# A change to a kernel

A Trainium2 kernel in raw Bass. Each change is traced through the code before it is run; then its result is given, and at the end why.

## The inputs

From the reference program:

~~~python
D_MODEL = 1024
BATCH = 1
SEQ = 1024
DEPTH = 2
DEC_BATCH = 1
DEC_SEQ = 32
PAST_LEN = 512
CHUNK = 64
N_MIXERS = 2
N_ATT = (DEPTH + N_MIXERS - 1) // N_MIXERS
N_REC = DEPTH // N_MIXERS
EPS = 1e-6
N_HEADS = 8
ATT_WIDTH = D_MODEL
HEAD_DIM = ATT_WIDTH // N_HEADS
N_KV_HEADS = 2
GROUP = N_HEADS // N_KV_HEADS
KV_WIDTH = N_KV_HEADS * HEAD_DIM
IDX_HEADS = 8
IDX_DIM = 128
MAX_SELECT = 256
QBLK = 128
ROPE_THETA = 10000.0
ATT_SCALE = HEAD_DIM ** -0.5
IDX_SCALE = (IDX_HEADS * IDX_DIM) ** -0.5
ATT_IN = 2 * ATT_WIDTH + 2 * KV_WIDTH + IDX_HEADS * IDX_DIM + IDX_DIM + IDX_HEADS
REC_HEADS = 8
REC_DK = 128
REC_DV = D_MODEL // REC_HEADS
REC_KW = REC_HEADS * REC_DK
REC_WIDTH = REC_HEADS * REC_DV
REC_IN = 2 * REC_KW + 2 * REC_WIDTH
kernel_name = 'dsa_hgrn2_streaming_step'
_drawn_inputs = setup_inputs
def setup_inputs(seed: int = 0) -> dict:
    key = jax.random.key(seed)
    ks = jax.random.split(key, 14)
    nrm = lambda kk, shape, scale: jax.random.normal(kk, shape, jnp.float32) * scale
    return {
        'x_prompt': nrm(ks[0], (BATCH, SEQ, D_MODEL), 1.0),
        'x_sample': nrm(ks[1], (DEC_BATCH, DEC_SEQ, D_MODEL), 1.0),
        'cache_k': nrm(ks[2], (N_ATT, DEC_BATCH, PAST_LEN, N_KV_HEADS, HEAD_DIM), 1.0),
        'cache_v': nrm(ks[3], (N_ATT, DEC_BATCH, PAST_LEN, N_KV_HEADS, HEAD_DIM), 1.0),
        'cache_kidx': nrm(ks[4], (N_ATT, DEC_BATCH, PAST_LEN, IDX_DIM), 1.0),
        'state_rec': nrm(ks[5], (N_REC, DEC_BATCH, REC_HEADS, REC_DK, REC_DV), 0.3),
        'norm_w': 1.0 + nrm(ks[6], (DEPTH, D_MODEL), 0.02),
        'final_norm_w': 1.0 + nrm(ks[7], (D_MODEL,), 0.02),
        'att_w_in': nrm(ks[8], (N_ATT, D_MODEL, ATT_IN), D_MODEL ** -0.5),
        'att_w_out': nrm(ks[9], (N_ATT, ATT_WIDTH, D_MODEL), ATT_WIDTH ** -0.5),
        'rec_w_in': nrm(ks[10], (N_REC, D_MODEL, REC_IN), D_MODEL ** -0.5),
        'rec_w_out': nrm(ks[11], (N_REC, REC_WIDTH, D_MODEL), REC_WIDTH ** -0.5),
        'rec_gnorm_w': 1.0 + nrm(ks[12], (N_REC, REC_HEADS, REC_DV), 0.02),
        'rec_lb_logits': nrm(ks[13], (N_REC, REC_KW), 0.5),
    }
def setup_inputs(seed=0):
    import zlib
    import numpy as np
    out = dict(_drawn_inputs(seed))
    spreads = {}
    factors = {'state_rec': 7.621, 'final_norm_w': 2.863, 'rec_gnorm_w': 5.538}
    for name, (base, spread) in spreads.items():
        noise = np.random.default_rng([zlib.crc32(name.encode()), seed]).standard_normal(out[name].shape)
        drawn = base * np.exp(spread * noise) if base else spread * noise
        out[name] = __import__('jax').numpy.asarray(drawn.astype(out[name].dtype))
    for name, factor in factors.items():
        out[name] = (out[name] * factor).astype(out[name].dtype)
    return out
~~~

## The kernel

This version passes the check below. Parts that the changes do not touch are left out, as marked.

~~~python
from contextlib import ExitStack
import numpy as np
import concourse.bass as bass
from concourse import mybir
ALU = mybir.AluOpType
ACT = mybir.ActivationFunctionType
AX = mybir.AxisListType
F32 = mybir.dt.float32
F32R = mybir.dt.float32r
BF16 = mybir.dt.bfloat16
U32 = mybir.dt.uint32
U8 = mybir.dt.uint8
# ... lines 13 to 15 left out
SEQ, DEC, PAST = 1024, 32, 512
# ... lines 17 to 21 left out
HEADS, KVH, GROUP, HD = 8, 2, 4, 128
# ... lines 23 to 34 left out
for _i in range(HEADS):
    TILES += [Q0 + P * _i, Z0 + P * _i]
RH, DK, DV = 8, 128, 128
REC_Q, REC_F, REC_V, REC_Z = range(4)
REC_TILES = [(_part, _head) for _head in range(RH) for _part in (REC_F, REC_Q, REC_V, REC_Z)]
# ... lines 40 to 42 left out
def rows(t):
    return DEC if t == SAMPLE else P
def span(t):
    return slice(t * P, t * P + rows(t))
def keys(t):
    return KEYS_S if t == SAMPLE else P * (t + 1)
class Space:
    def __init__(self, nc, start):
        self.nc, self.at = nc, start
# ... lines 52 to 57 left out
def build(nc, io):
    with ExitStack() as ctx:
        def sem(name):
            return ctx.enter_context(nc.semaphore(name))
# ... lines 62 to 70 left out
        S = dict(io=io, sem=sem, ps=ps, wide=wide, ident=ident, columns=columns, half=half, stats=stats,
                 lo_at=lo_at, third_at=third_at, rest_at=rest_at)
# ... lines 73 to 84 left out
        S["q_dram"] = nc.dram_tensor("q_rotated", (HEADS, HD, T), F32, kind="Internal").ap()
        S["h_dram"] = nc.dram_tensor("residual", (T, D), F32, kind="Internal").ap()
        S["g_dram"] = nc.dram_tensor("gated", (RH, DV, T), F32, kind="Internal").ap()
# ... lines 88 to 93 left out
        S["score"] = space("score", [P, sum(keys(t) for t in range(2, NT))])
        S["open"] = space("open_mask", [P, 3 * P])
        v_at = space.at - (3 * P + sum(keys(t) for t in range(2, NT)) - PAST // P * 384) * 4
# ... lines 97 to 102 left out
        S["q_first"] = Space(nc, space.at)("q_first", [P, 2, HEADS, P])
# ... lines 104 to 125 left out
def split_normed(dve, S, layer, bank, g, t, tr_ready, count, hi_done, lo_done, act_hi_done=None):
# ... lines 127 to 133 left out
    else:
        own = count if layer else t + 1
        dve.tensor_tensor(hi, x, w.unsqueeze(2).to_broadcast([P, 4, r]), ALU.mult).then_inc(hi_done, 1)
        dve.wait_ge(hi_done, own)
    for k in range(4):
        last = dve.scalar_tensor_tensor(S["hn_lo"][:, 4 * g + k, span(t)], x[:, k], w[:, k:k + 1],
                                        hi[:, k].bitcast(F32), ALU.mult, ALU.subtract)
# ... lines 141 to 150 left out
def out_weights_lo(engine, S, c):
    (ks, cols), n = weight_pieces()[c], c // 2
    engine.wait_ge(S["wo_hi_done"], c + 1)
    engine.tensor_tensor(S["wo_lo"][:, ks, cols], S["wo_raw"][:, ks, cols], S["wo_hi"][n][:, ks, :].bitcast(F32),
                         ALU.subtract).then_inc(S["wo_lo_done"], 1)
# ... lines 156 to 171 left out
def norm_stats_pool(pool, stats, half, t, squares_ready, count, pool_order, rstd_ready):
    r = rows(t)
    pool.wait_ge(squares_ready, count)
    pool.tensor_scalar(stats[0:r, 1, t:t + 1], stats[0:r, 0, t:t + 1], 1.0 / D, EPS, ALU.mult,
# ... lines 176 to 214 left out
def input_norm(nc, S):
    io, sem, ps, wide = S["io"], S["sem"], S["ps"], S["wide"]
# ... lines 217 to 300 left out
    def vector(dve):
        def scale(t):
# ... lines 303 to 306 left out
            dve.scalar_tensor_tensor(xn[0:r, t % 2, :], xin[0:r, t % 3, :], stats[0:r, 2, t:t + 1],
                                     norm_w[0:r], ALU.mult, ALU.mult).then_inc(xn_ready, 1)
# ... lines 309 to 355 left out
def attention_project(nc, S):
    io, sem, ps, wide, hn = S["io"], S["sem"], S["ps"], S["wide"], (S["hn_hi"], S["hn_lo"])
# ... lines 358 to 363 left out
    at, off = {}, 0
    for t in itiles:
        at[t] = off
        off += keys(t)
    units = []
    for c, col in enumerate(tiles):
        if col == K0 + P:
            for t in itiles:
                for piece in range((keys(t) + 511) // 512):
# ... lines 373 to 380 left out
    N = len(units)
    dves = [u[0] == "rope" for u in units]
    n_act = list(range(N + 1))
    n_dve = [sum(dves[:i]) for i in range(N + 1)]
    n_rope = [sum(u[0] in ("rope", "q") for u in units[:i]) for i in range(N + 1)]
    n_q = [sum(u[0] == "q" for u in units[:i]) for i in range(N + 1)]
    n_score = [sum(u[0] == "score" for u in units[:i]) for i in range(N + 1)]
    first_score = next(i for i, u in enumerate(units) if u[0] == "score")
    last_of_tile = {u[1]: i for i, u in enumerate(units) if u[0] != "score"}
    after = {}
# ... lines 391 to 409 left out
    act_read, dve_read = sem("act_read"), sem("dve_read")
    sin_done, cos_done, rope_done, ki_s_done = sem("sin_done"), sem("cos_done"), sem("rope_done"), sem("ki_s_done")
    scored, order = sem("scored"), sem("select_order")
# ... lines 413 to 425 left out
    if True:
        def sync(sp):
# ... lines 428 to 460 left out
            for stored_q in q_stored:
                sp.wait_ge(stored_q, 16 * n_q[N] // 2)
# ... lines 463 to 466 left out
        S["units_read"], S["ropes_read"], S["k_rows_out"] = (act_read, n_act[N]), (dve_read, n_dve[N]), k_out
        def tensor(pe):
# ... lines 469 to 486 left out
            for i, (kind, c, part, target) in enumerate(units):
# ... lines 488 to 491 left out
                if i >= 4:
                    if n_act[i - 3]:
                        pe.wait_ge(act_read, n_act[i - 3])
                    if n_dve[i - 3]:
                        pe.wait_ge(dve_read, n_dve[i - 3])
# ... lines 497 to 503 left out
                else:
                    t, n = target, keys(target)
# ... lines 506 to 514 left out
        def scalar(act):
# ... lines 516 to 525 left out
            def count_signs(step):
                act.wait_ge(proposed, step + 1)
                for i in SIGNED:
                    t = itiles[i]
                    act.activation(signs[0:rows(t), 0:keys(t)], score[0:rows(t), at[t]:at[t] + keys(t)], ACT.Sign,
# ... lines 531 to 534 left out
            for i, (kind, c, part, target) in enumerate(units):
# ... lines 536 to 554 left out
                else:
                    s, r, n = n_score[i], rows(target), keys(target)
# ... lines 557 to 568 left out
        def gpsimd(pool):
# ... lines 570 to 575 left out
            def add_sine():
                if pending:
# ... lines 578 to 580 left out
                    else:
                        pool.wait_ge(dve_read, n_dve[i + 1])
# ... lines 583 to 585 left out
            for i, (kind, c, part, target) in enumerate(units):
# ... lines 587 to 593 left out
                pool.tensor_tensor(swapped[:, r % 3, :], swapped[:, r % 3, :],
                                   sin[:, part * CW:(part + 1) * CW], ALU.mult).then_inc(sin_done, 1)
                if kind == "q":
                    pool.tensor_tensor(rotated(i), rotated(i), cos[:, part * CW:(part + 1) * CW],
                                       ALU.mult).then_inc(cos_done, 1)
# ... lines 599 to 608 left out
        def vector(dve):
            n_order = 0
            def step(instruction):
                nonlocal n_order
                n_order += 1
                instruction.then_inc(order, 1)
            def link(instruction):
                step(instruction)
                dve.wait_ge(order, n_order)
            def tile(i, t):
                return score[0:rows(t), at[t]:at[t] + keys(t)]
            def close(t):
                if t != SAMPLE:
                    step(dve.memset(score[0:BLK, at[t] + keys(t) - BLK:at[t] + keys(t)], FAR))
            def flat(j):
                return sel[:, j, :]
            def begin():
# ... lines 626 to 631 left out
                dve.wait_ge(order, n_order)
                for i, t in enumerate(itiles):
                    count(i, t, 0.0, ALU.is_ge, NI)
                dve.wait_ge(order, n_order)
            def turn():
                link(dve.tensor_tensor(flat(0), counts[:, NI:2 * NI], limits[:, 0, :], ALU.is_ge))
                step(dve.tensor_scalar(flat(1), flat(0), 2.0, -1.0, ALU.mult, ALU.add))
                link(dve.tensor_tensor(flat(2), flat(0), limits[:, 2, :], ALU.mult))
                link(dve.tensor_tensor(flat(2), flat(2), limits[:, 1, :], ALU.add))
                for i, t in enumerate(itiles):
                    step(dve.tensor_scalar(sel[:, 3, i:i + 1], flat(2)[:, i:i + 1], -2.0 if i in SIGNED else -1.0,
                                           keys(t) + 1.0, ALU.mult, ALU.add))
                for i, t in enumerate(itiles):
                    r = rows(t)
                    step(dve.tensor_scalar(tile(i, t), tile(i, t), sel[0:r, 1, i:i + 1], None, ALU.mult))
                dve.wait_ge(order, n_order)
                for t in itiles:
                    close(t)
                dve.wait_ge(order, n_order)
            def count(i, t, bound, op, first):
                r = rows(t)
                dve.wait_ge(order, n_order - (i > 0))
                step(dve.tensor_scalar(marks[0:r, i % 2, 0:keys(t)], tile(i, t), bound, 0.0, op, ALU.add,
                                       accum_out=counts[0:r, first + i:first + i + 1]))
            def search(n):
# ... lines 657 to 660 left out
                def decide():
                    dve.wait_ge(order, n_order)
# ... lines 663 to 670 left out
            def next_float():
                found, up = bits[:, BITS % 2, :], bits[:, (BITS + 1) % 2, :]
                link(dve.tensor_scalar(up, found, 0x7F800000, None, ALU.bitwise_and))
                link(dve.tensor_scalar(up.bitcast(F32), up.bitcast(F32), 2.0 ** -23, None, ALU.mult))
# ... lines 675 to 679 left out
                dve.wait_ge(order, n_order)
# ... lines 681 to 684 left out
                dve.wait_ge(order, n_order)
                link(dve.copy_predicated(found, bits[:, 2, :], up))
            dve.wait_ge(const_in, 48)
            work = [begin, turn]
            begun = False
            for i, (kind, c, part, target) in enumerate(units):
                if kind == "rope":
                    dve.wait_ge(act_read, n_act[i + 1])
                    dst = rotated(i)
                    dve.tensor_tensor(dst, ps[i % 4][:, 0:CW], cos[:, part * CW:(part + 1) * CW],
                                      ALU.mult).then_inc(dve_read, 1)
                elif kind == "score":
                    s, r, n, h = n_score[i], rows(target), keys(target), c
                    size = n if n <= 512 else n // 2
                    dst = score[0:r, at[target] + part * size:at[target] + (part + 1) * size]
                    if s == 0:
                        dve.wait_ge(v_read, NT)
                        dve.wait_ge(cache_tr, 3)
                    dve.wait_ge(act_read, n_act[i + 1])
                    if h == 0:
                        dve.tensor_scalar(dst, relu[0:r, s % 2, 0:size], wi[0:r, target, h:h + 1], None,
                                          ALU.mult).then_inc(scored, 1)
                    else:
                        dve.wait_ge(scored, s)
                        dve.scalar_tensor_tensor(dst, relu[0:r, s % 2, 0:size], wi[0:r, target, h:h + 1], dst,
                                                 ALU.mult, ALU.add).then_inc(scored, 1)
                if kind != "score" and n_score[i] == n_score[N]:
                    if not begun:
                        begun = True
                        dve.wait_ge(scored, n_score[i])
                    if kind == "rope" and work:
                        work.pop(0)()
            for n in range(BITS):
                search(n)
            next_float()
    return dict(sync=sync, tensor=tensor, scalar=scalar, gpsimd=gpsimd, vector=vector)
def attention(nc, S):
    sem, ps, wide, pT, q_dram = S["sem"], S["ps"], S["wide"], S["pT"], S["q_dram"]
    gT, kT, v, ident = S["gT"], S["kT"], S["v"], S["ident"]
    kTs, cv, score, opened = S["kTs"], S["cv"], S["score"], S["open"]
    items = [(t, h) for t in range(NT) for h in range(HEADS)]
    N, LAG, RING = len(items), 4, 5
    masks, off = {0: opened[:, 0:P], 1: opened[:, P:3 * P]}, 0
    for t in range(2, NT):
        masks[t] = score[0:rows(t), off:off + keys(t)]
        off += keys(t)
    def banks(i):
        n = (keys(items[i][0]) + P - 1) // P
        return [(a, min(4, n - a)) for a in range(0, n, 4)]
    first_bank = [sum(len(banks(j)) for j in range(i)) for i in range(N + 1)]
    def key_rows(t, j):
# ... lines 736 to 743 stand in the diff
    w_out = S["io"]["att_w_out"][0].rearrange("(k p) c -> p k c", p=P)
    space = Space(nc, S["lo_at"])
    probs = space("probs", [P, RING, SEQ])
    low = space("low", [P, 3, N])
    q_next = space("q_tile", [P, 2, HEADS, P])
    q_in_first = [sem("q_in_first0"), sem("q_in_first1")]
    def queries(t):
        return (S["q_first"] if t < 2 else q_next)[:, t % 2]
    def wait_queries(engine, t):
        if t < 2:
            engine.wait_ge(q_in_first[t], 16)
        else:
            engine.wait_ge(q_in[t % 2], 16 * (t // 2))
    if True:
        def sync(sp):
            for t in range(NT):
                if t == 2:
                    sp.wait_ge(logits_ready, 1)
                elif t >= 4:
                    sp.wait_ge(logits_ready, HEADS * (t - 1))
                sp.dma_start(queries(t)[:, :, 0:rows(t)],
                             q_dram[:, :, span(t)].rearrange("h p t -> p h t")).then_inc(
                                 q_in_first[t] if t < 2 else q_in[t % 2], 16)
                if t == 3:
                    sp.wait_ge(logits_ready, 2 * HEADS)
                    for ks, cols in weight_pieces():
                        sp.dma_start(S["wo_raw"][:, ks, cols], w_out[:, ks, cols]).then_inc(wo_in, 16)
            S["rows_stored"](sp)
# ... lines 772 to 780 stand in the diff
                n = keys(t)
                if t == SAMPLE:
                    pe.wait_ge(keys_done, 1)
                if i >= 2:
                    pe.wait_ge(logits_read, i - 1)
                if h == 0:
                    wait_queries(pe, t)
                src = kTs if t == SAMPLE else kT
                for a in range(0, n, 512):
                    e = min(n, a + 512)
                    last = pe.matmul(logits[0:rows(t), i % 2, a:e], queries(t)[:, h, 0:rows(t)],
                                     src[:, h // GROUP, a:e], start=True, stop=True)
                last.then_inc(logits_ready, 1)
            def transpose(i):
                t, h = items[i]
                r = rows(t)
                pe.wait_ge(probs_ready, i + 1)
                for u, (a, n) in enumerate(banks(i), first_bank[i]):
                    if u >= 2:
                        pe.wait_ge(pT_out, u - 1)
                    for j in range(a, a + n):
                        kr = key_rows(t, j)
                        last = pe.transpose(ps[u % 2][0:kr, (j - a) * P:(j - a) * P + r],
                                            probs[0:r, i % RING, j * P:j * P + kr], ident[0:r, 0:r])
                    last.then_inc(pT_ready, 1)
            def mix(g, quarter):
                t, h = items[4 * g]
                kv, r = h // GROUP, rows(t)
                if quarter == 0:
                    pe.wait_ge(pT_out, first_bank[4 * g + 4])
                    if g >= 2:
                        pe.wait_ge(gated, g - 1)
                n = (keys(t) + P - 1) // P
                for j in range((n * quarter + 3) // 4, (n * (quarter + 1) + 3) // 4):
                    kr = key_rows(t, j)
                    src = cv[:, j] if t == SAMPLE and j < PAST // P else v[0:kr, SAMPLE if t == SAMPLE else j]
                    last = pe.matmul(ps[2 + g % 2][:, 0:4 * r].rearrange("p (g q) -> p g q", g=4),
                                     src[:, kv * HD:(kv + 1) * HD], pT[0:kr, g % 2, j, :, 0:r],
                                     start=j == 0, stop=j == n - 1)
                    if j == n - 1:
                        last.then_inc(mixed, 1)
            pe.wait_ge(S["k_rows_out"], NT)
            pe.wait_ge(S["cache_out"], 3)
            for i in range(N + LAG + 4):
                if i == LAG:
                    pe.wait_ge(*S["units_read"])
                    pe.wait_ge(*S["ropes_read"])
                if i < N:
                    multiply(i)
                if 0 <= i - LAG < N:
                    transpose(i - LAG)
                if i >= LAG + 4:
                    mix((i - LAG - 4) // 4, (i - LAG) % 4)
        def vector(dve):
            n_order = 0
            def link(instruction):
                nonlocal n_order
                n_order += 1
                instruction.then_inc(order, 1)
                dve.wait_ge(order, n_order)
            def marking(t):
                i, r, n, x = t - 2, rows(t), keys(t), masks[t]
                sign, bound, left = (sel[0:r, j, i:i + 1] for j in (1, 3, 4))
                above, on, rank = marks[0:r, 0, 0:n], marks[0:r, 1, 0:n], ranks[0:r, 0:n]
                def start():
                    link(dve.tensor_tensor(bound, bits[0:r, 1, i:i + 1].bitcast(F32), sign, ALU.mult))
                    link(dve.tensor_scalar(x, x, sign, None, ALU.mult))
                    if t != SAMPLE:
                        link(dve.memset(x[0:BLK, n - BLK:n], FAR))
                return [
                    start,
                    lambda: link(dve.tensor_scalar(above, x, bound, 0.0, ALU.is_gt, ALU.add,
                                                   accum_out=counts[0:r, i:i + 1])),
                    lambda: link(dve.tensor_scalar(on, x, bound, None, ALU.is_equal)),
                    lambda: link(dve.tensor_tensor(left, limits[0:r, 0, i:i + 1], counts[0:r, i:i + 1], ALU.subtract)),
                    lambda: link(dve.tensor_tensor_scan(rank, on, on, 0.0, ALU.add, ALU.max)),
                    lambda: link(dve.scalar_tensor_tensor(rank, rank, left, on, ALU.is_le, ALU.mult)),
                    lambda: link(dve.scalar_tensor_tensor(rank, rank, 1.0, above, ALU.subtract, ALU.add)),
                    lambda: link(dve.tensor_scalar(x, rank, OFF, None, ALU.mult)),
                ]
            def shift(i):
                t, h = items[i]
                r, n = rows(t), keys(t)
                dve.wait_ge(logits_ready, i + 1)
                if i >= RING:
                    dve.wait_ge(pT_ready, first_bank[i - RING + 1])
# ... lines 867 to 880 stand in the diff
                dve.tensor_tensor(gT[:, h:h + 4, span(t)],
                                  ps[2 + g % 2][:, 0:4 * rows(t)].rearrange("p (g q) -> p g q", g=4),
                                  gT[:, h:h + 4, span(t)], ALU.mult).then_inc(gated, 1)
            dve.wait_ge(S["open_done"], 3)
            dve.wait_ge(*S["units_read"])
            S["rows_stored"](dve)
            for i in range(N + 12):
                if i < N:
                    t, h = items[i]
                    if h == 0 and 2 <= t + 1 < NT:
                        steps = marking(t + 1)
                    shift(i)
# ... lines 893 to 899 stand in the diff
            for i in range(N + LAG):
                if i < N:
                    t, h = items[i]
                    r, n = rows(t), keys(t)
                    act.wait_ge(logits_read, i + 1)
                    act.activation(probs[0:r, i % RING, 0:n], probs[0:r, i % RING, 0:n], ACT.Exp, scale=-1.0,
                                   bias=low[0:r, 0, i:i + 1], accum_out=low[0:r, 1, i:i + 1]).then_inc(exp_done, 1)
                if i >= LAG:
                    t, h = items[i - LAG]
                    g = (i - LAG) // 4
                    if g >= 2 and h % 4 == 0:
                        act.wait_ge(mixed, g - 1)
                    for u, (a, m) in enumerate(banks(i - LAG), first_bank[i - LAG]):
                        kr = key_rows(t, a)
                        act.wait_ge(pT_ready, u + 1)
                        act.copy(pT[0:kr, g % 2, a:a + m, h % 4, 0:rows(t)],
                                 ps[u % 2][0:kr, :].rearrange("p (j q) -> p j q", j=4)[:, 0:m, 0:rows(t)]
                                 ).then_inc(pT_out, 1)
                if i in (6 * HEADS, 7 * HEADS):
                    act.wait_ge(wo_in, 64)
                    out_weights_hi(act, S, i // HEADS - 6)
    return dict(sync=sync, tensor=tensor, scalar=scalar, gpsimd=gpsimd, vector=vector)
def out_and_recur(nc, S):
    first, later = attention_out(nc, S), recurrence(nc, S)
    with nc.Block() as block:
        @block.sync
        def _(sp):
            first["sync"](sp)
            later["sync"](sp)
        @block.tensor
        def _(pe):
            first["tensor"](pe)
            later["tensor"](pe)
        @block.scalar
        def _(act):
            first["scalar"](act)
            later["scalar"](act)
        @block.gpsimd
        def _(pool):
            first["gpsimd"](pool)
            later["gpsimd"](pool)
        @block.vector
        def _(dve):
            first["vector"](dve)
            later["vector"](dve)
def attention_out(nc, S):
    io, sem, ps, wide = S["io"], S["sem"], S["ps"], S["wide"]
    stats, half, gT, ident = S["stats"], S["half"], S["gT"], S["ident"]
    w_lo_done, x_in = S["wo_lo_done"], [sem("x2_in0"), sem("x2_in1")]
    g_hi_done, g_lo_done, shifted = sem("g_hi_done"), sem("g_lo_done"), sem("sample_rows")
    out_ready, h_ready, squares_ready = sem("out_ready"), sem("h_ready"), sem("sq1")
    mean_ready, rstd_ready, hn_scaled = sem("mean1"), sem("rstd1"), sem("hn_scaled")
# ... lines 952 to 954 left out
    space.at = S["wo_at"] + KT * D * 4
# ... lines 956 to 965 left out
    if True:
# ... lines 967 to 1001 left out
        def vector(dve):
# ... lines 1003 to 1010 left out
            for c in range(2, 4):
                out_weights_lo(dve, S, c)
            for t in range(NT):
# ... lines 1014 to 1033 left out
                dve.tensor_scalar(hn[0:r, :], h[0:r, t % 2, :], stats[0:r, 2, t:t + 1], None,
                                  ALU.mult).then_inc(hn_scaled, 1)
# ... lines 1036 to 1073 left out
    part, head = REC_TILES[c]
# ... lines 1075 to 1084 left out
def recurrence(nc, S):
    io, sem, ps, wide, hn = S["io"], S["sem"], S["ps"], S["wide"], (S["hn_hi"], S["hn_lo"])
    g_dram, ident, columns, half = S["g_dram"], S["ident"], S["columns"], S["half"]
    SLOTS = REC_SLOTS
    PER_HEAD = 12
    products, at = [], {}
    def plan(kind, head, g, level=None):
        at[kind, head, g, level] = len(products)
# ... lines 1093 to 1097 left out
    for p in range(RH):
        for g in range(3):
            plan("v_T", p, g)
        if p:
            for g in range(3):
                plan("out_T", p - 1, g)
        for g in range(3):
            plan("k_T", p, g)
# ... lines 1106 to 1112 left out
    for g in range(3):
        plan("out_T", RH - 1, g)
    by_act = [u[0] in ("k_T", "v_T", "out") for u in products]
    n_act = [sum(by_act[:i]) for i in range(len(products) + 1)]
    n_dve = [i - n for i, n in enumerate(n_act)]
    def states_done(head):
        return n_dve[at["state", head, 2, None] + 1]
# ... lines 1120 to 1126 left out
    STORED = RH - 2
    const_in, lb_exp, lb_done = sem("rec_const_in"), sem("lb_exp"), sem("lb_done")
    acc_ready, acc_read = sem("racc_ready"), sem("racc_read")
    product_ready, act_read, dve_read = sem("product_ready"), sem("pact_read"), sem("pdve_read")
    diff_ready, exp_done = sem("diff_ready"), sem("decay_done")
# ... lines 1132 to 1136 left out
    order = sem("rec_order")
# ... lines 1138 to 1149 left out
    kbT = space("k_to_end_rows", [P, NT, DK])
# ... lines 1151 to 1161 left out
    bound = space("bound", [P, 6, RH])
# ... lines 1163 to 1178 left out
    if True:
        def sync(sp):
# ... lines 1181 to 1189 left out
            sp.wait_ge(acc_ready, RH * PER_HEAD)
# ... lines 1191 to 1195 left out
        def tensor(pe):
            def project(i):
                c, part = divmod(i, 3)
                if i >= 4:
                    pe.wait_ge(acc_read, i - 3)
                elif i >= 2:
                    pe.wait_ge(S["out_read"], 2 * SAMPLE - 3 + i)
                else:
                    pe.wait_ge(S["sample_read"], i + 1)
                if i < 3:
                    pe.wait_ge(S["hn_lo1"], 2 * (((part + 1) * CW + P - 1) // P))
                if part == 0:
                    pe.wait_ge(lo_done, c + 1)
                last = product(pe, ps[i % 4][:, 0:CW], [lambda n, x=x: x[:, c % SLOTS, n, :] for x in w],
                               [lambda n, x=x: x[:, n, part * CW:(part + 1) * CW] for x in hn])
                last.then_inc(acc_ready, 1)
            def multiply(kind, head, g, level=None):
                i = at[kind, head, g, level]
                if i >= 4:
                    if n_act[i - 3]:
                        pe.wait_ge(act_read, n_act[i - 3])
                    if n_dve[i - 3]:
                        pe.wait_ge(dve_read, n_dve[i - 3])
                tokens, cs, r = group(g)
                slot = head % 2
                for j, c in enumerate(range(cs.start, cs.stop)):
                    out = wide[0:r, i % 4, j * P:(j + 1) * P]
                    at_c = slice(c * P, c * P + r)
                    if kind == "k_T":
                        if j == 0 and g == 0:
                            pe.wait_ge(k_scaled, 8 * head + 1)
                        last = pe.transpose(out, kb[:, at_c], ident[:])
                    elif kind == "v_T":
                        if j == 0 and g == 0:
                            pe.wait_ge(acc_read, head * PER_HEAD + 9)
                        last = pe.transpose(out, vT[:, at_c], ident[:])
                    elif kind == "state":
                        if j == 0:
                            pe.wait_ge(act_read, n_act[max(at["k_T", head, g, None], at["v_T", head, g, None]) + 1])
                        last = pe.matmul(wide[:, i % 4, j * P:(j + 1) * P], kbT[0:r, c, :], v[0:r, slot, c, :],
                                         start=True, stop=True)
                    elif kind == "pairs":
                        if j == 0:
                            pe.wait_ge(q_scaled, 8 * head + 2 + level)
                            pe.wait_ge(k_scaled, 8 * head + 2 + level)
                        left, right = (k[:, slot, at_c], q[:, slot, at_c]) if level == LEVELS else (
                            levels[:, level, at_c], levels[:, level, at_c])
                        last = pe.matmul(out[:, 0:r], left, right, start=True, stop=True)
                    elif kind == "out":
                        if j == 0 and g == 0:
                            pe.wait_ge(q_scaled, 8 * head + 1)
                            pe.wait_ge(dve_read, states_done(head))
                        if j == 0:
                            pe.wait_ge(dve_read, n_dve[at["pairs", head, g, LEVELS - 1] + 1])
                        last = pe.matmul(out, pairs[0:r, c, 0:r], v[0:r, slot, c, :], start=True, stop=c == 0)
                        if c:
                            state = s0[:, slot, :] if g == 2 else states[:, c - 1, :]
                            last = pe.matmul(out, qb[:, at_c], state, start=False, stop=True)
                    else:
                        if j == 0 and g == 0:
                            pe.wait_ge(out_done, 2 * (head + 1))
                        last = pe.transpose(wide[:, i % 4, j * P:j * P + r], o[0:r, c, :], ident[0:r, 0:r])
                last.then_inc(product_ready, 1)
            project(0)
            project(1)
            S["turn_sample"](pe)
            project(2)
            for p in range(RH):
# ... lines 1264 to 1280 stand in the diff
                for level in [LEVELS] + list(range(LEVELS)):
                    for g in pair_groups(level):
                        multiply("pairs", p, g, level)
                for g in range(3):
                    multiply("out", p, g)
            for g in range(3):
                multiply("out_T", RH - 1, g)
        def scalar(act):
            def read_projection(i):
                head, j = divmod(i, PER_HEAD)
                slot, (part, third) = head % 2, divmod(j, 3)
                function = (ACT.Sigmoid, ACT.Silu, ACT.Copy, ACT.Silu)[part]
                dst = (k[:, slot], q[:, slot], vT, zT[:, slot])[part]
                act.wait_ge(acc_ready, i + 1)
                act.activation(dst[:, third * CW:(third + 1) * CW], ps[i % 4][:, 0:CW], function).then_inc(acc_read, 1)
            def read_product(kind, head, g, dst):
                i = at[kind, head, g, None]
                tokens, cs, r = group(g)
                n = cs.stop - cs.start
                act.wait_ge(product_ready, i + 1)
                src = wide[0:r, i % 4, :].rearrange("p (c x) -> p c x", x=P)[:, 0:n]
                act.copy(dst[0:r, cs, :], src).then_inc(act_read, 1)
            act.wait_ge(lb_done, 1)
            act.activation(bound[:, 1, :], bound[:, 0, :], ACT.Exp).then_inc(lb_exp, 1)
            def forget_gate(head):
# ... lines 1306 to 1312 stand in the diff
            def decay(head, j):
                x = qb[:] if j == 0 else kb[:] if j == 1 else (
                    levels[:, j - 2, 0:SEQ if j - 2 < LEVELS and P >> (j - 1) >= DEC else T])
                act.wait_ge(diff_ready, 9 * head + 1 + j)
                act.activation(x, b[:, 0:T] if j == 0 else x, ACT.Exp).then_inc(exp_done, 1)
            def split(c):
                if SLOTS <= c < len(REC_TILES):
                    rec_weights_hi(act, S, c)
            def final_weights_hi(c):
                ks, cols = weight_pieces()[c]
                act.wait_ge(wf_in[c], 16)
                act.copy(S["wf_hi"][:, ks, cols], S["wf_raw"][:, ks, cols]).then_inc(wf_hi_done, 1)
            forget_gate(0)
            split(SLOTS)
            for p in range(RH):
                u = p * PER_HEAD
                if p >= 2:
                    act.wait_ge(q_scaled, 8 * (p - 1))
                for j in range(3, 6):
                    read_projection(u + j)
                split(4 * p + 1 + SLOTS)
                for j in range(5):
                    decay(p, j)
                if p:
                    act.wait_ge(product_ready, at["v_T", p - 1, 2, None] + 1)
                if p == 0:
                    wait_h_stored(act)
                for j in range(6, 9):
                    read_projection(u + j)
# ... lines 1342 to 1360 stand in the diff
                    read_product("out", p, g, o)
            final_weights_hi(3)
        def gpsimd(pool):
            def split(c):
                if SLOTS <= c < len(REC_TILES):
                    rec_weights_lo(pool, S, c)
            def keep(head):
                pool.wait_ge(g_ready, head + 1)
                pool.tensor_scalar(k[:, head % 2, :], k[:, head % 2, :], -1.0, 1.0, ALU.mult, ALU.add).then_inc(k_ready, 1)
            def store_gated(head):
                pool.wait_ge(dve_read, n_dve[at["out_T", head, 2, None] + 1])
                pool.dma_start(g_dram[head], gT[:]).then_inc(g_stored, 16)
            keep(0)
            split(SLOTS)
            for head in range(RH):
                slot = head % 2
                if head >= 2:
                    pool.wait_ge(product_ready, at["out", head - 2, 2, None] + 1)
                    pool.wait_ge(dve_read, states_done(head - 2))
                pool.dma_start(s0[:, slot, :], io["state_rec"][0, 0, head]).then_inc(s0_in[slot], 16)
                split(4 * head + 1 + SLOTS)
                pool.wait_ge(k_ready, head + 1)
                pool.wait_ge(exp_done, 9 * head + 2)
                pool.tensor_tensor(kb[:], kb[:], k[:, slot, :], ALU.mult).then_inc(k_scaled, 1)
                for level in range(LEVELS):
                    if level == 3:
                        split(4 * head + 2 + SLOTS)
                    m = P >> (level + 1)
                    x = level_view(levels[:, level], m)[:, :, 0, :]
                    pool.wait_ge(exp_done, 9 * head + 3 + level)
                    pool.tensor_tensor(x, x, level_view(k[:, slot], m)[:, :, 0, :],
                                       ALU.mult).then_inc(k_scaled, 1)
                pool.wait_ge(exp_done, 9 * head + 9)
                pool.wait_ge(k_scaled, 8 * head + 7)
                x = level_view(k[:, slot], 1)[:, :, 1, :]
                pool.tensor_tensor(x, x, level_view(levels[:, LEVELS], 1)[:, :, 0, :],
                                   ALU.mult).then_inc(k_scaled, 1)
                split(4 * head + 3 + SLOTS)
                if 1 <= head <= STORED:
                    store_gated(head - 1)
                if head + 1 < RH:
                    keep(head + 1)
                    split(4 * head + 4 + SLOTS)
                else:
                    for c in range(2):
                        final_weights_lo(pool, c)
                for c in range(2):
                    cs, r = ((slice(0, SAMPLE), P), (slice(SAMPLE, NT), DEC))[c]
                    pool.wait_ge(act_read, n_act[at["out", head, 1 + c, None] + 1])
                    pool.tensor_tensor(squares[0:r, cs], o[0:r, cs], o[0:r, cs], ALU.mult).then_inc(squares_done, 1)
                pool.wait_ge(sums_done, 2 * head + 2)
                pool.tensor_scalar(sums[:, 1, :], sums[:, 0, :], 1.0 / DV, EPS, ALU.mult, ALU.add).then_inc(mean_done, 1)
# ... lines 1413 to 1415 left out
                pool.wait_ge(dve_read, states_done(head))
# ... lines 1417 to 1419 left out
            for stored in state_stored:
                pool.wait_ge(stored, 32 * (RH // 2))
        def vector(dve):
            n_order = 0
            def link(instruction):
                nonlocal n_order
                n_order += 1
                instruction.then_inc(order, 1)
                dve.wait_ge(order, n_order)
# ... lines 1429 to 1434 left out
            link(dve.reciprocal(bound[:, 2, :], bound[:, 1, :]))
            link(dve.tensor_tensor(bound[:, 3, :], bound[:, 1, :], bound[:, 2, :], ALU.mult))
            link(dve.tensor_tensor(bound[:, 4, :], bound[:, 3, :], bound[:, 3, :], ALU.subtract))
            link(dve.tensor_scalar(bound[:, 5, :], bound[:, 4, :], -1.0, 1.0, ALU.mult, ALU.add))
            dve.wait_ge(const_in, 32)
            link(dve.tensor_copy(masks[:].rearrange("p l t -> p (l t)"), wide_masks))
            def gate_out(head):
                if head >= STORED:
                    dve.wait_ge(acc_ready, RH * PER_HEAD)
                for g in range(3):
                    i = at["out_T", head, g, None]
# ... lines 1446 to 1449 left out
                    dve.scalar_tensor_tensor(gT[:, tokens] if head < STORED else S["gT"][:, head, tokens],
                                             wide[:, i % 4, 0:(cs.stop - cs.start) * r], columns[:, 3, head:head + 1],
                                             zT[:, head % 2, tokens], ALU.mult, ALU.mult).then_inc(dve_read, 1)
            def differences(head):
# ... lines 1454 to 1457 left out
                dve.tensor_tensor_scan(b[:, 0:T], reset[:], logs[:], 0.0, ALU.mult, ALU.add).then_inc(diff_ready, 1)
# ... lines 1459 to 1477 left out
            def scale_queries(head):
                slot = head % 2
                dve.wait_ge(exp_done, 9 * head + 1)
                link(dve.tensor_copy(decay_end[:, 0:SAMPLE], qb[:, P - 1:SEQ:P]))
                link(dve.tensor_copy(decay_end[:, SAMPLE:NT], qb[:, T - 1:T]))
                dve.tensor_tensor(qb[:], qb[:], q[:, slot, :], ALU.mult).then_inc(q_scaled, 1)
                for level in range(LEVELS):
                    m = P >> (level + 1)
                    x = level_view(levels[:, level], m)[:, :, 1, :]
                    dve.wait_ge(exp_done, 9 * head + 3 + level)
                    dve.tensor_tensor(x, x, level_view(q[:, slot], m)[:, :, 1, :], ALU.mult).then_inc(q_scaled, 1)
                dve.wait_ge(exp_done, 9 * head + 9)
                dve.wait_ge(q_scaled, 8 * head + 7)
                x = level_view(q[:, slot], 1)[:, :, 1, :]
                dve.tensor_tensor(x, x, level_view(levels[:, LEVELS], 1)[:, :, 1, :], ALU.mult).then_inc(q_scaled, 1)
            def forget(head):
                dve.wait_ge(acc_read, head * PER_HEAD + 3)
                dve.tensor_scalar(k[:, head % 2, :], k[:, head % 2, :], bound[:, 5, head:head + 1], bound[:, 4, head:head + 1], ALU.mult,
# ... lines 1496 to 1498 left out
            def carry(head):
# ... lines 1500 to 1504 left out
                for g in range(3):
# ... lines 1506 to 1508 left out
                    for j, c in enumerate(range(cs.start, cs.stop)):
# ... lines 1510 to 1519 left out
                        last = dve.scalar_tensor_tensor(new, old, decay_end[:, c:c + 1], part, ALU.mult, ALU.add)
                        if c == cs.stop - 1:
                            last.then_inc(dve_read, 1)
                            dve.wait_ge(dve_read, n_dve[i + 1])
                        else:
                            link(last)
            def select_pairs(head):
                for g in range(3):
# ... lines 1528 to 1532 left out
                    dve.tensor_tensor(pairs[0:r, cs, 0:r], part, twos[0:r, 0:r].unsqueeze(1).to_broadcast([r, n, r]),
                                      ALU.mult).then_inc(dve_read, 1)
                before = {g: at["pairs", head, g, LEVELS] for g in range(3)}
                for level in range(LEVELS):
                    for g in pair_groups(level):
# ... lines 1538 to 1546 left out
                        dve.wait_ge(dve_read, n_dve[before[g] + 1])
                        dve.copy_predicated(dst, mask.unsqueeze(1).to_broadcast([r, n, blocks, m]), part).then_inc(dve_read, 1)
# ... lines 1549 to 1554 left out
            def norm(head):
                dve.wait_ge(rstd_done, head + 1)
                for c, (cs, r) in enumerate(sets):
                    n = cs.stop - cs.start
                    x = o[0:r, cs]
                    dve.tensor_tensor(x, x, sums[0:r, 2, cs].unsqueeze(2).to_broadcast([r, n, DV]),
                                      ALU.mult).then_inc(out_done, 1)
            forget(0)
            for p in range(RH):
# ... lines 1564 to 1567 left out
                if p + 1 < RH:
# ... lines 1569 to 1572 left out
            norm_sums(RH - 1)
            norm(RH - 1)
            final_weights_lo(dve, 3)
            gate_out(RH - 1)
    return dict(sync=sync, tensor=tensor, scalar=scalar, gpsimd=gpsimd, vector=vector)
def final_out(nc, S):
    io, sem, ps = S["io"], S["sem"], S["ps"]
# ... lines 1580 to 1593 left out
    with nc.Block() as block:
# ... lines 1595 to 1618 left out
        def _(dve):
# ... lines 1620 to 1624 left out
            for t in range(NT):
# ... lines 1626 to 1644 left out
                dve.scalar_tensor_tensor(y[0:r, t % 2, :], h[0:r, t % 2, :], stats[0:r, 2, t:t + 1], fw[0:r, :],
                                         ALU.mult, ALU.mult).then_inc(y_ready, 1)
# ... lines 1647 to 1675 left out
OUTPUTS = [("y_prompt", (1, SEQ, D)), ("y_sample", (1, DEC, D)), ("k_prompt", (1, 1, SEQ, KVH, HD)),
           ("v_prompt", (1, 1, SEQ, KVH, HD)), ("kidx_prompt", (1, 1, SEQ, 128)),
           ("state_rec_prompt", (1, 1, RH, DK, DV)), ("k_sample", (1, 1, DEC, KVH, HD)),
           ("v_sample", (1, 1, DEC, KVH, HD)), ("kidx_sample", (1, 1, DEC, 128)),
           ("state_rec_sample", (1, 1, RH, DK, DV))]
# ... lines 1681 to 1699 left out
def kernel(**inputs):
# ... lines 1701 to 1706 left out
    for name, a in given.items():
# ... lines 1708 to 1714 left out
~~~

## The check

Each version is built for the chip and then run in the instruction-level simulator with its race detector on. The run must end, and the outputs must be finite and agree with the reference within bounds. A version can fail by a data race, a semaphore race, a deadlock, NaN or inf, wrong values, a read of memory that it has not written, or a refusal by the build. The simulator fills memory that was never written with NaN and refuses most reads of bytes that still belong to an earlier tile.

## Change 1, to the kernel above

~~~diff
--- before.py
+++ after.py
@@ -736,8 +736,8 @@
         return DEC if t == SAMPLE and j == PAST // P else P
     keys_done = sem("sample_keys_done")
     logits_ready, logits_read, exp_done = sem("logits_ready"), sem("logits_read"), sem("exp_done")
-    inv_done, probs_ready, pT_ready, pT_out = sem("inv_done"), sem("probs_ready"), sem("pT_ready"), sem("pT_out")
-    mixed, gated, order = sem("mixed"), sem("gated"), sem("mark_order")
+    probs_ready, pT_ready, pT_out = sem("probs_ready"), sem("pT_ready"), sem("pT_out")
+    mixed, gated, order, inv_done = sem("mixed"), sem("gated"), sem("mark_order"), sem("inv_done")
     counts, limits, sel, bits, marks, ranks = (S[n] for n in ("counts", "limits", "sel", "bits", "marks", "ranks"))
     logits = wide[:].rearrange("p (s b) c -> p s (b c)", s=2)
     q_in, wo_in = [sem("q_in0"), sem("q_in1")], sem("wo_in")
@@ -772,9 +772,15 @@
             sp.wait_ge(S["v_stored"], 32)
             sp.wait_ge(wo_in, 64)
         def gpsimd(pool):
+            def divide(i):
+                t, h = items[i]
+                r, n = rows(t), keys(t)
+                pool.wait_ge(inv_done, i + 1)
+                pool.tensor_scalar(probs[0:r, i % RING, 0:n], probs[0:r, i % RING, 0:n], low[0:r, 2, i:i + 1], None,
+                                   ALU.mult).then_inc(probs_ready, 1)
             pool.tensor_copy(kTs[:, :, PAST:], kT[:, :, SEQ:T]).then_inc(keys_done, 1)
-            for c in range(2):
-                out_weights_lo(pool, S, c)
+            for i in range(N):
+                divide(i)
         def tensor(pe):
             def multiply(i):
                 t, h = items[i]
@@ -867,14 +873,6 @@
                 dve.tensor_tensor_reduce(out=probs[0:r, i % RING, 0:n], in0=logits[0:r, i % 2, 0:n],
                                          in1=masks[t], scale=-ATT_SCALE, scalar=3.0e38, op0=ALU.add,
                                          op1=ALU.min, accum_out=low[0:r, 0, i:i + 1]).then_inc(logits_read, 1)
-            def divide(i):
-                t, h = items[i]
-                r, n = rows(t), keys(t)
-                dve.wait_ge(exp_done, i + 1)
-                dve.reciprocal(low[0:r, 2, i:i + 1], low[0:r, 1, i:i + 1]).then_inc(inv_done, 1)
-                dve.wait_ge(inv_done, i + 1)
-                dve.tensor_scalar(probs[0:r, i % RING, 0:n], probs[0:r, i % RING, 0:n], low[0:r, 2, i:i + 1], None,
-                                  ALU.mult).then_inc(probs_ready, 1)
             def gate(g):
                 t, h = items[4 * g]
                 dve.wait_ge(mixed, g + 1)
@@ -893,7 +891,11 @@
                     if 2 <= t + 1 < NT:
                         steps.pop(0)()
                 if 2 <= i <= N + 1:
-                    divide(i - 2)
+                    t, h = items[i - 2]
+                    dve.wait_ge(exp_done, i - 1)
+                    dve.reciprocal(low[0:rows(t), 2, i - 2:i - 1], low[0:rows(t), 1, i - 2:i - 1]).then_inc(inv_done, 1)
+                if i in (6 * HEADS + 4, 7 * HEADS + 4):
+                    out_weights_lo(dve, S, i // HEADS - 6)
                 if i >= 12 and i % 4 == 0:
                     gate((i - 12) // 4)
         def scalar(act):
@@ -1264,17 +1266,20 @@
                 u = p * PER_HEAD
                 for j in range(3, 9):
                     project(u + j)
+                project(u + 9)
                 for g in range(3):
                     multiply("v_T", p, g)
-                for j in range(9, 12):
+                for j in range(10, 12):
                     project(u + j)
                 if p:
                     for g in range(3):
                         multiply("out_T", p - 1, g)
+                if p + 1 < RH:
+                    project(u + PER_HEAD)
                 for g in range(3):
                     multiply("k_T", p, g)
                 if p + 1 < RH:
-                    for j in range(3):
+                    for j in range(1, 3):
                         project(u + PER_HEAD + j)
                 for g in range(3):
                     multiply("state", p, g)
@@ -1306,7 +1311,11 @@
                 if head >= 2:
                     act.wait_ge(product_ready, at["pairs", head - 2, 1, LEVELS] + 1)
                     act.wait_ge(k_scaled, 8 * (head - 1))
-                for j in range(3):
+                read_projection(head * PER_HEAD)
+                if head:
+                    for g in range(3):
+                        read_product("k_T", head - 1, g, kbT)
+                for j in range(1, 3):
                     read_projection(head * PER_HEAD + j)
                 act.wait_ge(g_ready, head + 1)
                 act.activation(logs[:], logs[:], ACT.Ln).then_inc(log_done, 1)
@@ -1342,19 +1351,20 @@
                 split(4 * p + 2 + SLOTS)
                 for j in range(5, 9):
                     decay(p, j)
+                if p >= 2:
+                    act.wait_ge(dve_read, n_dve[at["out_T", p - 2, 2, None] + 1])
+                read_projection(u + 9)
                 for g in range(3):
                     read_product("v_T", p, g, v[:, p % 2])
-                if p >= 2:
-                    act.wait_ge(dve_read, n_dve[at["out_T", p - 2, 2, None] + 1])
-                for j in range(9, 12):
+                for j in range(10, 12):
                     read_projection(u + j)
                 split(4 * p + 3 + SLOTS)
-                for g in range(3):
-                    read_product("k_T", p, g, kbT)
                 if p + 1 < RH:
                     forget_gate(p + 1)
                     split(4 * p + 4 + SLOTS)
                 else:
+                    for g in range(3):
+                        read_product("k_T", p, g, kbT)
                     for c in range(3):
                         final_weights_hi(c)
                 for g in range(3):
~~~

### Trace

1. Hunks in order.
 - Semaphores: `inv_done` is created later in the list; the set of names is unchanged.
 - Attention `gpsimd`: gains `divide(i)` for 72 items (`inv_done`, `probs`, `low`, `probs_ready`) and loses `out_weights_lo` for c = 0, 1.
 - Attention `vector`: `divide` is removed. The loop keeps the reciprocal (`exp_done`, `inv_done`) and gains `out_weights_lo(dve, S, 0)` at i = 52 and c = 1 at i = 60.
 - Recurrence `tensor`: `project(u + 9)` moves before `v_T`, and `project(u + PER_HEAD)` before `k_T`.
 - `forget_gate`: the `k_T` read of head-1 goes between projection reads 0 and 1.
 - Act loop: the `out_T` wait and read u+9 go before the `v_T` reads. The `k_T` read leaves the loop except for p = 7.

2. Operands of Pool `divide`. `probs` and `low` are `Space` tensors in SBUF at `lo_at`; no PSUM is touched, so the Trainium skill's page "PSUM — Partial Sum Buffer" does not forbid it. The scalar is a [r, 1] fp32 slice in the same partitions. In-place elementwise work keeps each core on its own 16 partitions. Pool already runs `tensor_scalar` elsewhere, with immediates; nothing printed forbids a pointer scalar.

3. Who orders Pool's read? Act's `Exp` writes `probs` and `low[...,1,...]` and increments `exp_done`. The DVE has `dve.wait_ge(exp_done, i - 1)` for item i-2, so item 0 waits 1 at i = 2, item 35 waits 36 at i = 37, and item 71 waits 72 at i = 73. The reciprocal then increments `inv_done`, and Pool waits `inv_done` i+1. The chain Act, DVE, Pool is complete for both `probs` and `low[...,2,...]`. Each item has its own column of `low`. The dropped DVE wait on `inv_done` protected only the DVE multiply, which is gone.

4. Is the ring of 5 still safe? `shift(5)` overwrites slot 0 after `dve.wait_ge(pT_ready, first_bank[1])`. That transpose waited `probs_ready` 1, which Pool's multiply of item 0 raised. `shift(71)` needs the transpose of item 66, which needed `probs_ready` 67. The write is ordered after Pool's in-place pass and PE's read.

5. Does the extra engine close a cycle? At DVE i = 40, `shift(40)` needs transpose(35). PE reaches it at its trip 39, after multiply(39), which waits `logits_read` 38. Transpose(35) needs Pool's divide(35), whose reciprocal was issued at DVE trip 37. Its second bank needs `pT_out` from item 34, copied by Act at trip 38, after exp(38). All of these precede DVE trip 40. `gate(g)` at trip 12+4g needs mix quarter 3 at PE trip 11+4g at the latest (an earlier quarter for g up to 5), and, for g up to 16, transpose(7+4g) there needs the reciprocal issued at DVE trip 9+4g. The last gate is at i = 80 with g = 17, inside range(84). No cycle.

6. Does rebinding `t, h` in the DVE loop damage a later use? `steps.pop(0)()` runs earlier, inside `if i < N`, and `t, h = items[i]` is set again on each such trip. `gate` has its own locals. The closures in `marking` bind their own `t`. Harmless.

7. `out_weights_lo` on the DVE. c = 0 at i = 52 waits `wo_hi_done` 1. Act converts piece 0 at the end of its trip 48, and the `exp_done` 51 already required at DVE trip 52 comes from Act trip 50. c = 1 at i = 60 needs Act trip 56, likewise passed. Act waits only `wo_in` 64, fed by sync after `logits_ready` 16. The bytes written are the same as before, at a point no earlier than `wo_hi_done` allowed. `wo_lo_done` now counts c = 0, 1 and then 2, 3, all from one engine in order. The same function already runs on the DVE for c = 2, 3, so the operands suit it.

8. Projection order in the recurrence. PE issues u+3..u+9, `v_T`, u+10, u+11, `out_T`, u+12, `k_T`, u+13, u+14. Indices stay ascending, so `acc_ready` and `ps[i % 4]` keep their meaning. Act reads 3..8, 9, 10, 11, then 12, 13, 14, also ascending. The product plan is unchanged, and Act's product reads stay `v_T`, `k_T`, `out`, so `n_act` still fits.

9. Waits of the moved projections, p = 0: project(9) needs `acc_read` 6, given by reads 0..5. Project(12) needs 9, given by reads 0..8. Projects 13 and 14 need 10 and 11, given by reads 9 and 10. All of these Act reads precede the `k_T` read. For p = 3 (u = 36), project(48) needs 45, given by reads through 44. For p = 7, project(93) needs 90, and `if p + 1 < RH` skips the next head. `lo_done` for tile 4p+4 comes from weight splits; in the printed order each such split on Pool and Act comes before any need for `k_T` of head p, whichever positive `SLOTS` holds.

10. Could Act's earlier `out_T` wait deadlock? At p it needs the DVE's read of `out_T` p-2. PE runs that product in its p-1 trip, and its own state p-1 g = 0 waits `dve_read` through that `out_T`, before `v_T` p is issued. Hence the wait never depends on the `v_T` p read now behind it. It still precedes read u+9, the first write of `zT[:, p % 2]`.

11. `k_T` inside `forget_gate(p+1)`. Act first waits for pairs p-1 and `k_scaled` 8p, both from earlier work, then read u+12, whose project precedes `k_T` on PE. State p waits for the `k_T` read, which comes after; nothing Act needs before it depends on state p. The DVE's `forget(p+1)` waits three projection reads, as it previously also sat behind the `k_T` read.

12. Does read u+12 now overwrite `k[:, (p+1) % 2]` too early? Its last readers are pairs p-1 on PE. The printed wait names group 1 of level `LEVELS`, and the earlier `k_T` read covered all products of head p-1. The `v_T` p read still comes before and waits `product_ready` beyond every product of p-1. Pool's use ends with `k_scaled` 8p. Closed.

13. `kb` and `kbT`. `decay(p+1, 1)` rewrites `kb` after `forget_gate(p+1)`, whose `k_T` read waits for PE's last transpose. `kbT` is rewritten only after `product_ready` of `k_T` p, past all of state p-1. For p = 7 the `else` branch reads `k_T` before state 7 needs it. No read is lost or doubled: heads 0..6 in `forget_gate` 1..7, head 7 in `else`.

14. Weighing: no fault was found. The riskiest access is Pool's in-place multiply of `probs`, closed by `pool.wait_ge(inv_done, i + 1)` before it and by the `probs_ready` to `pT_ready` chain before slot reuse. The remaining doubt is in left-out lines, chiefly the DVE's recurrence order. The forecast is a pass.

Verdict before the run: it passes the check (chance of passing: 87 in 100).

### Result

The version passed the check. It also gave the right result on a Trainium2 chip.

## Why change 1 passed

A near version deadlocked:

~~~text
DeadlockException: Deadlock detected!
simulate(): machine quiescent with 31 timeline(s) still parked — deadlock:
  core 0 I-276: parked on SemWait { wait: SyncWait { sync_type: semaphore, id: 158, ant_name: Some("logits_ready"), wait_mode: sem_ge_imm, wait_value: Some(16), wait_reg: None }, receive_overhead_ns: 0 }
  core 0 I-3122: parked on SemWait { wait: SyncWait { sync_type: semaphore, id: 161, ant_name: Some("probs_ready"), wait_mode: sem_ge_imm, wait_value: Some(1), wait_reg: None }, receive_overhead_ns: 29 }
[cut]
~~~

From that version to this one:

~~~diff
--- before.py
+++ after.py
@@ -773,7 +773,13 @@
             sp.wait_ge(wo_in, 64)
         def gpsimd(pool):
+            def divide(i):
+                t, h = items[i]
+                r, n = rows(t), keys(t)
+                pool.wait_ge(inv_done, i + 1)
+                pool.tensor_scalar(probs[0:r, i % RING, 0:n], probs[0:r, i % RING, 0:n], low[0:r, 2, i:i + 1], None,
+                                   ALU.mult).then_inc(probs_ready, 1)
             pool.tensor_copy(kTs[:, :, PAST:], kT[:, :, SEQ:T]).then_inc(keys_done, 1)
-            for c in range(2):
-                out_weights_lo(pool, S, c)
+            for i in range(N):
+                divide(i)
         def tensor(pe):
             def multiply(i):
~~~

Moving `divide` to Pool could most easily have broken the producer of `probs_ready`. In the change, `divide` leaves the DVE, so its last `.then_inc(probs_ready, 1)` is the one in Pool's `divide`, driven by `for i in range(N): divide(i)`. The near version lacks those lines: after its `tensor_copy`, Pool only runs `out_weights_lo` for two pieces, and no printed attention instruction raises `probs_ready`.

The message fits. I-3122, likely PE's `transpose(0)`, is parked on `probs_ready` >= 1. PE reaches it at trip 4, after `multiply(0)` to `multiply(4)`, so `logits_ready` stops at 5. I-276, likely sync at `t == 3`, then waits for 16 for ever. The rest of the list is cut.

The rule, from the code: every wait needs a reachable increment. Here `exp_done` releases the DVE's reciprocal, its `inv_done` releases Pool's `pool.wait_ge(inv_done, i + 1)`, and Pool's increment releases `pe.wait_ge(probs_ready, i + 1)`. That chain also orders the in-place multiply after Act's `Exp` and before slot reuse, since `shift` waits `pT_ready` of the item five earlier. In the kernel before the change, the DVE's `divide` supplied both increments.

The two low weight pieces lost by Pool are issued on the DVE at i = 52 and 60. The version also gave the right result on a chip.

The trace in hindsight. Steps 3 to 5 decided it: the Act, DVE, Pool, PE chain and the ring of 5 recount correctly (item 71 waits 72 at i = 73; `shift(71)` needs item 66; the last gate is at i = 80).

Step 12 is false in "waits `product_ready` beyond every product of p-1": `plan("out_T", p - 1, g)` comes after `plan("v_T", p, g)`, so those three products of head p-1 come later. They do not read `k`; the pairs, which do, come before.

Step 9's `lo_done` claim ("whichever positive `SLOTS` holds") rests on left-out lines, as does the DVE's recurrence order that step 14 leaves open. The pass settles both for this program in the simulator.

To carry over. When a stage moves to another engine, find the instruction that now raises each semaphore the stage used to raise, and follow it from its first waiter through to the reuse of its ring slot.
